# A change to a kernel

A Trainium2 kernel in Tile. Each change is traced through the code before it is run; then its result is given, and at the end why.

## The inputs

From the reference program:

~~~python
D_MODEL = 1024
BATCH = 1
SEQ = 256
DEPTH = 2
N_MIXERS = 2
HEAD_DIM = 64
NSA_HEADS = D_MODEL // HEAD_DIM
NSA_KV_GROUPS = 4
NSA_HEADS_PER_GROUP = NSA_HEADS // NSA_KV_GROUPS
CMP_BLOCK = 32
CMP_STRIDE = 16
CMP_HIDDEN = 256
SLC_BLOCK = 64
SLC_TOPK = 16
WINDOW = 512
Q_BLOCK = 128
N_BRANCHES = 3
NSA_Q_WIDTH = NSA_HEADS * HEAD_DIM
NSA_KV_WIDTH = NSA_KV_GROUPS * HEAD_DIM
NSA_PROJ = NSA_Q_WIDTH + 2 * N_BRANCHES * NSA_KV_WIDTH + N_BRANCHES * NSA_HEADS
ROPE_THETA = 500000.0
ROPE_DIM = HEAD_DIM // 4
RWKV_HEAD_SIZE = 64
RWKV_HEADS = D_MODEL // RWKV_HEAD_SIZE
DECAY_LORA = 64
AAA_LORA = 64
MV_LORA = 32
GATE_LORA = 160
D_FF = 4 * D_MODEL
N_NSA = (DEPTH + N_MIXERS - 1) // N_MIXERS
N_RWKV = DEPTH // N_MIXERS
N_VRES = max(N_RWKV - 1, 0)
NORM_EPS = 1e-5
GN_EPS = 64e-5
NEG_INF = -1e30
SEL_FORCE = 1e30
kernel_name = "nsa_rwkv7_hybrid_trunk"
~~~

The reference program's inputs, by name, type and shape:

~~~text
x: float32 [1, 256, 1024]
norm_mix: float32 [2, 1024]
norm_mlp: float32 [2, 1024]
norm_final: float32 [1024]
mlp_w1: float32 [2, 1024, 4096]
mlp_w2: float32 [2, 4096, 1024]
nsa_w_in: float32 [1, 1024, 2608]
nsa_cmp_pe_k: float32 [1, 32, 64]
nsa_cmp_w1_k: float32 [1, 2048, 256]
nsa_cmp_w2_k: float32 [1, 256, 64]
nsa_cmp_pe_v: float32 [1, 32, 64]
nsa_cmp_w1_v: float32 [1, 2048, 256]
nsa_cmp_w2_v: float32 [1, 256, 64]
nsa_w_out: float32 [1, 1024, 1024]
rwkv_x_mix: float32 [1, 6, 1024]
rwkv_w_rkv: float32 [1, 3, 1024, 1024]
rwkv_w0: float32 [1, 1024]
rwkv_w1: float32 [1, 1024, 64]
rwkv_w2: float32 [1, 64, 1024]
rwkv_a0: float32 [1, 1024]
rwkv_a1: float32 [1, 1024, 64]
rwkv_a2: float32 [1, 64, 1024]
rwkv_g1: float32 [1, 1024, 160]
rwkv_g2: float32 [1, 160, 1024]
rwkv_k_k: float32 [1, 1024]
rwkv_k_a: float32 [1, 1024]
rwkv_r_k: float32 [1, 1024]
rwkv_ln_w: float32 [1, 1024]
rwkv_ln_b: float32 [1, 1024]
rwkv_w_out: float32 [1, 1024, 1024]
rwkv_v0: float32 [0, 1024]
rwkv_v1: float32 [0, 1024, 32]
rwkv_v2: float32 [0, 32, 1024]
~~~

## The kernel

This version passes the check below. Parts that the changes do not touch are left out, as marked.

~~~python
from contextlib import ExitStack
import numpy as np
import concourse.bass as bass
import concourse.tile as tile
from concourse import mybir
from concourse._compat import with_exitstack
F32 = mybir.dt.float32
F32R = mybir.dt.float32r
AF = mybir.ActivationFunctionType
ALU = mybir.AluOpType
AX = mybir.AxisListType
PSUM = bass.MemoryType.PSUM
D = 1024
S = 256
NT = S // 128
KT = D // 128
DFF = 4 * D
H = 16
DH = 64
G = 4
NCMP = 15
EPS = 1e-5
GN_EPS = 64e-5
SCALE = DH ** -0.5
NEG = -1e30
KAPPA = -0.5 * float(np.exp(-0.5))
C = 64
NCH = S // C
(V_GN0, V_GM0, V_GN1, V_GM1, V_MR, V_MW, V_MK, V_MV, V_MA, V_MG,
 V_A0, V_KK, V_KA, V_RK) = range(14)
NV = 14
NSA_ORDER = ("K a0 h0 h1 l2 q0 q1 q2 q3 h2 G l3 T0 s0 a1 h3 s1 w0 H q4 q5 q6 q7 w1 "
             "C0 T1 s2 C1 s3 s4 P0 v0 v1 w2 P1 v2 s5 w3 s6 w4 v3 w5 v4 v5 w6 s7 v6 w7 v7").split()
LAG = 2
TAIL = 4
NF = DFF // 128
NPERM, NMID, NSLOT = 12, 18, 29
def _mlp_order():
    o, done = [], 0
    for f in range(NF):
        o.append((0, f))
        if f >= LAG and done < NF - TAIL:
            o.append((1, done))
            done += 1
    return o + [(1, f) for f in range(done, NF)]
# ... lines 46 to 83 left out
CONST, COFF = _consts()
def _chunk_b(w, k0, c0):
    return w[k0 * 128:(k0 + 2) * 128, c0:c0 + 512].reshape(2, 128, 512).transpose(1, 0, 2).reshape(128, 1024)
def _chunk_a(w, c0):
    return w[:, c0:c0 + 128].reshape(8, 128, 128).transpose(1, 0, 2).reshape(128, 1024)
def _head_order():
    return [(2 * gp + s) * 4 + hg for gp in range(2) for hg in range(4) for s in range(2)]
def _prepare(i):
    i = {k: np.asarray(v) for k, v in i.items()}
# ... lines 93 to 105 left out
    def mlp(l):
        w2s = i["mlp_w2"][l].reshape(NF, 128, D)
        for j, f in _mlp_order():
            ch.append(w2s[f] if j else _chunk_a(i["mlp_w1"][l], f * 128))
    mlp(0)
    rkv = i["rwkv_w_rkv"][0]
# ... lines 112 to 117 left out
    def ktile(w):
        return f(w.reshape(-1, 128, w.shape[1]).transpose(1, 0, 2).reshape(128, -1))
# ... lines 120 to 139 left out
_INS = ["wb", "x", "wg", "cw1k", "cw1v", "cw2", "vecs", "l1", "w2", "a2", "g2", "rows", "cst"]
@with_exitstack
def trunk(ctx: ExitStack, tc: tile.TileContext, wb, x_in, wg, cw1k, cw1v, cw2, vecs_in, l1, w2, a2, g2, rows,
          cst_in, out, stage=99, dbg=None):
    nc = tc.nc
    mm = nc.tensor.matmul
    act = nc.scalar.activation
    V = nc.vector
    P = nc.gpsimd
    cons = ctx.enter_context(tc.tile_pool(name="cons", bufs=1))
    wpool = ctx.enter_context(tc.tile_pool(name="wpool", bufs=1))
    ps = ctx.enter_context(tc.tile_pool(name="ps", bufs=4, space=PSUM))
    x = cons.tile([128, NT, D], F32, name="x")
    cst = cons.tile([128, CONST.shape[1]], F32, name="cst")
    vec = cons.tile([128, vecs_in.shape[1]], F32, name="vec")
    def load_x(t):
        for cb in range(2):
            nc.sync.dma_start(x[:, t, cb * 512:(cb + 1) * 512], x_in[:, t, cb * 512:(cb + 1) * 512])
# ... lines 158 to 160 left out
    def cc(name, **kw):
        o, n = COFF[name]
        a = cst[:, o:o + n]
        if kw:
            pat = kw.pop("pat")
            a = a.rearrange(pat, **kw)
        return a
    def vcol(v, k):
        return vec[:, v * KT + k:v * KT + k + 1]
    ident = cc("ident")
    neg_half = cons.tile([128, NT], F32, name="neg_half")
    P.memset(neg_half, -0.5)
    act(cons.tile([128, NT], F32, name="warm"), neg_half, AF.Copy)
    def pmm(shape, name):
        return ps.tile(shape, F32, tag="mm", name=name)
    def pacc(name, shape=(128, 512)):
        return ps.tile(list(shape), F32, tag="acc", name=name)
    wnext = [0]
    def wchunk(pattern=None, alloc=None, **dims):
        n = wnext[0]
        wnext[0] += 1
        st = wpool.tile([128, 1024], F32, tag="wst", bufs=4, name=f"wst{n}")
        nc.sync.dma_start(st, wb[n])
        alloc = alloc or (lambda tag: wpool.tile([128, 1024], F32R, tag=tag, bufs=5, name=f"{tag}{n}"))
# ... lines 185 to 187 left out
        V.tensor_tensor(wl, st, wh.bitcast(F32), op=ALU.subtract)
# ... lines 189 to 195 left out
    def big(shape, name, dt=F32, lim=NSLOT, hi=False):
        i = next((j for j in free if hi and j >= NMID), None) or next(j for j in free if j < lim)
        free.remove(i)
        t_ = (cons if i < NPERM else slot_pool[i < NMID]).tile(shape, dt, tag=f"s{i}", name=name)
        held[id(t_)] = (i, t_)
        return t_
    def done(*tiles):
        for t_ in tiles:
            if isinstance(t_, list):
                done(*t_)
            else:
                free.append(held.pop(id(t_))[0])
    def halves(name, dt=F32, n=S, lim=NSLOT, hi=False):
        return [big([128, 4, n], f"{name}{i}", dt, lim, hi) for i in range(2)]
    def kt(h, k, n=1):
        return h[k // 4][:, k % 4] if n == 1 else h[k // 4][:, k % 4:k % 4 + n]
    def mm3(o, lh, ll, rh, rl, first, last):
        mm(o, lh, rh, start=first, stop=False)
        mm(o, lh, rl, start=False, stop=False)
        return mm(o, ll, rh, start=False, stop=last)
    def mean_sq(name, pool, scr=None):
        ms = pool.tile([128, NT], F32, name=f"ms_{name}")
        if scr is None:
            scr = pool.tile([128, D], F32, tag="scr", bufs=1, name=f"scr_{name}")
        for t in range(NT):
            act(scr, x[:, t], AF.Square, accum_out=ms[:, t:t + 1])
        V.tensor_scalar(ms, ms, 1.0 / D, EPS, op0=ALU.mult, op1=ALU.add)
        return ms
    def rsqrt(ms, name, pool):
        r = pool.tile([128, ms.shape[1]], F32, name=f"rs_{name}")
        P.tensor_tensor(r, ms, neg_half[:, :ms.shape[1]], op=ALU.pow)
        return r
    last_split = [None, None]
    def after_split():
        es = ExitStack()
        for i_ in last_split:
            es.enter_context(tc.issue_after(i_.ins))
        return es
    def transposed_split(src, gv, h, l, t, name, cbs=(0, 1)):
        sl = slice(t * 128, (t + 1) * 128)
        for k in (4 * cb for cb in cbs):
            p = pmm([128, 4, 128], f"{name}p")
            for j in range(4):
                nc.tensor.transpose(p[:, j], src[:, t, (k + j) * 128:(k + j + 1) * 128], ident)
            for j in range(4):
                hh = kt(h, k + j)[:, sl]
                last_split[0] = act(hh, p[:, j], AF.Copy, scale=vcol(gv, k + j))
                last_split[1] = V.scalar_tensor_tensor(kt(l, k + j)[:, sl], p[:, j], vcol(gv, k + j), hh.bitcast(F32),
                                                       op0=ALU.mult, op1=ALU.subtract)
    def gemm_b(hT, lT, evac, ncols, ahead=None):
        for _ in gemm_parts(hT, lT, evac, ncols, ahead):
            pass
    def gemm_parts(hT, lT, evac, ncols, ahead=None):
        for cb in range(ncols // 512):
            acc = [pacc(f"acc{t}") for t in range(NT)]
            for kh in range(4):
                wh, wl = ahead.pop(0) if ahead else wchunk("p (k c) -> p k c", k=2)
                for t in range(NT):
                    for k in range(2):
# ... lines 255 to 262 left out
    def out_proj(hT, lT, name, after, tail=TAIL, hold=(), own=2):
# ... lines 264 to 266 left out
        def slot(tag):
            extra.append(big([128, 1024], f"{name}{tag}", F32R))
            return extra[-1]
        def part(kh, cb, t):
            if (kh, cb) not in wch:
                with ExitStack() as he:
                    for x_ in hold[min(len(wch), len(hold) - 1)] if hold else ():
                        he.enter_context(tc.issue_after(x_))
                    wch[kh, cb] = wchunk("p (k c) -> p k c", slot if len(wch) >= 8 - own else None, k=2)
            if (t, cb) not in acc:
                acc[t, cb] = pacc(f"{name}a{t}{cb}")
# ... lines 278 to 290 left out
        for t in range(NT):
            rest = sorted(od[-tail:], key=lambda o: (o[0] > 1 and o[1] + 1, o)) if t else od[-tail:]
            for i, (kh, cb) in enumerate(rest):
                part(kh, cb, t)
# ... lines 295 to 300 left out
    def mlp_input(gv, name):
        h, l = halves(f"{name}h", F32R, lim=NMID), halves(f"{name}l", F32R, lim=NMID)
        return (h, l), lambda t, cb: transposed_split(x, gv, h, l, t, name, (cb,))
    def mlp(hl, name, after, early=lambda: None):
        h, l = hl
        with tc.tile_pool(name=f"mlp{name}", bufs=1) as mp:
            r2 = mp.tile([128, NT], F32, name=f"r2{name}")
            acc = [[pacc(f"mo{t}{cb}") for cb in range(2)] for t in range(NT)]
            qq, w2 = {}, {}
            def second(f, t, cbs=(0, 1)):
                qh, ql = qq[f]
                if f not in w2:
                  with after_split() if f < 2 else ExitStack():
                    w2[f] = wchunk(alloc=(lambda tag: mp.tile([128, 1024], F32R, name=f"t{tag}{f}")) if f >= NF - TAIL else None)
                w2h, w2l = w2[f]
                sl = slice(t * 128, (t + 1) * 128)
                for cb in cbs:
                    cs = slice(cb * 512, (cb + 1) * 512)
                    m_ = mm3(acc[t][cb], qh[:, sl], ql[:, sl], w2h[:, cs], w2l[:, cs], f == 0, f == NF - 1)
                return m_
            for j, f in _mlp_order():
# ... lines 322 to 324 left out
                elif not j:
                    with after_split() if f in (2, 3) else ExitStack():
                        w1h, w1l = wchunk("p (k c) -> p k c", k=8)
                    pu = pmm([128, S], "mu")
                    for k in range(KT):
                        mm3(pu, w1h[:, k], w1l[:, k], kt(h, k), kt(l, k), k == 0, k == KT - 1)
                    r = mp.tile([128, S], F32, name="mr", bufs=3)
                    act(r, pu, AF.Relu)
                    q = mp.tile([128, S], F32, name="mq", bufs=3)
                    act(q, r, AF.Square)
                    qh = mp.tile([128, S], F32R, name="mqh", bufs=TAIL + 2)
                    act(qh, q, AF.Copy)
                    ql = mp.tile([128, S], F32R, name="mql", bufs=TAIL + 2)
# ... lines 338 to 348 left out
            for t in range(NT):
                for cbs in ((0,), (1,)) if t else ((0, 1),):
                    with tc.issue_after(m_.ins) if t else ExitStack():
                        for f in range(NF - TAIL, NF):
                            m_ = second(f, t, cbs)
# ... lines 354 to 357 left out
    def nsa():
        with ExitStack() as es:
            pool = es.enter_context(tc.tile_pool(name="nsa", bufs=1))
            kc = [big([128, 2 * G, 2, DH], f"kc{t}") for t in range(NT)]
            ks = pool.tile([128, NT, 512], F32, name="ks")
            kw = pool.tile([128, NT, 512], F32, name="kw")
            q = pool.tile([128, NT, D], F32, name="q")
            gate = pool.tile([128, NT, 3, H], F32, name="gate")
            cosd = cc("cosd", pat="p (t d) -> p t d", t=NT)
            sind = cc("sind", pat="p (t d) -> p t d", t=NT)
            def rope(a, t, n):
                v = a[:, :n * DH].rearrange("p (h d) -> p h d", d=DH)
                u1 = pool.tile([128, n, 16], F32, tag="rope1", bufs=2, name="rope1")
                u2 = pool.tile([128, n, 16], F32, tag="rope2", bufs=2, name="rope2")
                c_ = cosd[:, t][:, None, :].to_broadcast([128, n, 16])
                V.tensor_tensor(u1, v[:, :, :16], c_, op=ALU.mult)
                V.tensor_tensor(u2[:, :, :8], v[:, :, 8:16], sind[:, t, :8][:, None, :].to_broadcast([128, n, 8]), op=ALU.mult)
                V.tensor_tensor(u2[:, :, 8:], v[:, :, :8], sind[:, t, 8:][:, None, :].to_broadcast([128, n, 8]), op=ALU.mult)
                V.tensor_tensor(v[:, :, :16], u1, u2, op=ALU.add)
            h, l = halves("n0h", F32R), halves("n0l", F32R)
            transposed_split(x, V_GN0, h, l, 0, "n0")
            ahead = [wchunk("p (k c) -> p k c", k=2)]
            load_x(1)
            transposed_split(x, V_GN0, h, l, 1, "n0")
            nc.sync.dma_start(cst[:, 128:], cst_in[:, 128:])
            with after_split():
                ms = mean_sq("n0", pool)
            rstd = rsqrt(ms, "n0", pool)
            def evac(cb, t, p):
                if cb == 0:
                    act(kc[t], p.rearrange("p (h d) -> p h d", d=DH)[:, :, None, :].to_broadcast([128, 2 * G, 2, DH]),
                        AF.Copy, scale=rstd[:, t:t + 1])
                    rope(kc[t].rearrange("p h a d -> p (h a d)"), t, 2 * G)
                    return
                dst = (None, ks[:, t], kw[:, t], q[:, t, :512], q[:, t, 512:])[cb]
                act(dst, p, AF.Copy, scale=rstd[:, t:t + 1])
                if cb < 3:
                    rope(dst, t, G)
                else:
                    rope(dst, t, 8)
            hT, lT = (lambda k, sl: kt(h, k)[:, sl]), (lambda k, sl: kt(l, k)[:, sl])
            gemm_b(hT, lT, evac, 1024, ahead)
            ahead += [wchunk("p (k c) -> p k c", k=2) for _ in range(4)]
            wgt = pool.tile([128, KT, 48], F32, name="wgt")
            nc.sync.dma_start(wgt, wg.rearrange("p (k c) -> p k c", k=KT))
            wgh = pool.tile([128, KT, 48], F32R, name="wgh")
            act(wgh, wgt, AF.Copy)
            wgl = pool.tile([128, KT, 48], F32R, name="wgl")
            V.tensor_tensor(wgl, wgt, wgh.bitcast(F32), op=ALU.subtract)
            def gates():
                pg = pmm([128, S], "pg")
                for k in range(KT):
                    mm3(pg[:48], wgh[:, k], wgl[:, k], kt(h, k), kt(l, k), k == 0, k == KT - 1)
                gT = pool.tile([128, S], F32, name="gT")
                act(gT[:48], pg[:48], AF.Copy)
                pg = pmm([128, NT, 48], "pgT")
                for t in range(NT):
                    nc.tensor.transpose(pg[:, t], gT[:48, t * 128:(t + 1) * 128], ident[:48, :48])
                hr = pool.tile([128, NT], F32, name="hr")
                V.tensor_scalar(hr, rstd, 0.5, None, op0=ALU.mult)
                for t in range(NT):
                    act(gate[:, t].rearrange("p b h -> p (b h)"), pg[:, t], AF.Tanh, scale=hr[:, t:t + 1])
                V.tensor_scalar(gate, gate, 0.5, 0.5, op0=ALU.mult, op1=ALU.add)
            kcb = pool.tile([128, 2, 32], F32, name="kcb")
            vcr = pool.tile([128, 2, 2, DH], F32, name="vcr")
            P.memset(kcb, 0.0)
            cp = pool
            w2t = cp.tile([128, 2, 2, DH], F32, name="w2t")
            nc.sync.dma_start(w2t, cw2.rearrange("p (a k d) -> p a k d", a=2, k=2))
            w1t, flat = [[], []], []
            def load_w1(i):
                for a, w1d in enumerate((cw1k, cw1v)):
                    w1t[a].append(cp.tile([128, 4, 256], F32, tag="w1t", bufs=4, name=f"w1t{a}{i}"))
                    nc.sync.dma_start(w1t[a][i], w1d[:, i * 1024:(i + 1) * 1024].rearrange("p (m c) -> p m c", m=4))
            load_w1(0)
            load_w1(1)
            for a in range(2):
                src = big([128, G, S], f"src{a}")
                for g in range(0, G, 2):
                    p = pmm([128, 2, S], "srcp")
                    for j in range(2):
                        for t in range(NT):
                            nc.tensor.transpose(p[:, j, t * 128:(t + 1) * 128],
                                                kc[t][:, a * G + g + j].rearrange("p a d -> p (a d)"), ident)
                    act(src[:64, g:g + 2, :], p[:64], AF.Copy)
                    V.tensor_copy(src[64:, g:g + 2, :S - 1], p[64:, :, 1:])
                fl = big([128, 16, G, 16], f"flat{a}")
                P.memset(fl[:, :, :, NCMP:], 0.0)
                flat.append(fl)
                for g in range(G):
                    sv = src[:, g, :]
                    s_ap = bass.AP(tensor=sv.tensor, offset=sv.offset, ap=[sv.ap[0], [2, 16], [16, NCMP]])
                    pe_ = vec[:, NV * KT + 16 * a:NV * KT + 16 * a + 16]
                    V.tensor_tensor(fl[:, :, g, :NCMP], s_ap, pe_[:, :, None].to_broadcast([128, 16, NCMP]), op=ALU.add)
                done(src)
            done(kc)
            gemm_b(hT, lT, lambda cb, t, p: evac(cb + 2, t, p), 512, ahead)
            ph = []
            def hidden(ms_):
                if not ph:
                    ph.append(pmm([128, 256], "ph"))
                for m in ms_:
                    for a in range(2):
                        mm(ph[0][a * 64:a * 64 + 64], flat[a][:, m].rearrange("p g n -> p (g n)"), w1t[a][m // 4][:, m % 4],
                           start=m == 0, stop=m == 15)
            u = cp.tile([128, 256], F32, name="gu")
            y = cp.tile([128, 256], F32, name="gy")
            def gelu():
                act(u, ph[0], AF.Copy)
                V.tensor_tensor(y, u, u, op=ALU.mult)
                V.tensor_scalar(y, y, 0.044715, 1.0, op0=ALU.mult, op1=ALU.add)
                V.tensor_tensor(y, y, u, op=ALU.mult)
                act(y, y, AF.Tanh, scale=float(np.sqrt(2.0 / np.pi)))
                V.tensor_scalar(y, y, 0.5, 0.5, op0=ALU.mult, op1=ALU.add)
                V.tensor_tensor(y, y, u, op=ALU.mult)
            hids = cp.tile([128, 2, 2, G, 16], F32, name="hids")
            ind2 = cc("ind2")
            def blocks():
                pht = pmm([128, 2, 128], "pht")
                for j in range(2):
                    nc.tensor.transpose(pht[:, j], y[:, j * 128:(j + 1) * 128], ident)
                V.tensor_copy(hids.rearrange("p j a g n -> p j (a g n)"), pht)
                hid = [hids[:, :, a] for a in range(2)]
                pk = pmm([128, G, 16], "pk")
                for s in range(2):
                    for j in range(2):
                        mm(pk[s * 64:(s + 1) * 64].rearrange("p g n -> p (g n)"), w2t[:, 0, j], hid[0][:, j].rearrange("p g n -> p (g n)"), start=j == 0, stop=j == 1)
                for s in range(2):
                    V.tensor_copy(kcb[s * 64:(s + 1) * 64, :, s * 16:(s + 1) * 16],
                                  pk[s * 64:(s + 1) * 64].rearrange("p (a b) n -> p a b n", b=2)[:, :, s, :])
                for gp in range(2):
                    hr_ = cp.tile([128, 2, 4, 32], F32, name="hrep", bufs=2)
                    V.tensor_copy(hr_, hid[1][:, :, 2 * gp:2 * gp + 2, :].rearrange("p j a n -> p j (a n)")[:, :, None, :]
                                  .to_broadcast([128, 2, 4, 32]))
                    pv = pmm([128, DH], "pv")
                    for j in range(2):
                        mm(pv, hr_[:, j].rearrange("p h n -> p (h n)"), w2t[:, 1, j], start=j == 0, stop=j == 1)
                    for s in range(2):
                        V.tensor_scalar(vcr[:, gp, s], pv, ind2[:, s:s + 1], None, op0=ALU.mult)
            att = es.enter_context(tc.tile_pool(name="att", bufs=1))
            qT, kT = [], []
            def keys():
                for gp in range(2):
                    kT.append(big([128, 2, 2, S], f"kT{gp}"))
                    for s in range(2):
                        P.memset(kT[gp][(1 - s) * 64:(2 - s) * 64, s], 0.0)
                    p = pmm([128, 2, S], "kTp")
                    for b, kk in enumerate((ks, kw)):
                        for t in range(NT):
                            nc.tensor.transpose(p[:, b, t * 128:(t + 1) * 128], kk[:, t, gp * 128:(gp + 1) * 128], ident)
                    for s in range(2):
                        V.tensor_copy(kT[gp][s * 64:(s + 1) * 64, s], p[s * 64:(s + 1) * 64])
            def queries(i):
                qT.append(big([128, 4, S], f"qT{i}"))
                for k in range(4 * i, 4 * i + 4, 2):
                    p = pmm([128, 2, S], "qTp")
                    for j in range(2):
                        for t in range(NT):
                            nc.tensor.transpose(p[:, j, t * 128:(t + 1) * 128], q[:, t, (k + j) * 128:(k + j + 1) * 128], ident)
                    act(qT[i][:, k % 4:k % 4 + 2], p, AF.Copy)
            cm = cc("cmask")
            oh, ol = [], []
            def scores(pr):
                gp, hg = divmod(pr, 4)
                st = att.tile([128, 3, 2, 2, 2], F32, name="st", bufs=3)
                es_ = []
                S0s = pmm([128, 2, 2, 128], "S0")
                for s in range(2):
                    S0 = S0s[:, s]
                    mm(S0, qT[gp][:, hg, 0:128], kT[gp][:, s, :, :128], start=True, stop=True)
                    S1 = pmm([128, 2, S], "S1")
                    mm(S1, qT[gp][:, hg, 128:256], kT[gp][:, s], start=True, stop=True)
                    e0 = att.tile([128, 2, 128], F32, name="e0", bufs=5)
                    e1 = att.tile([128, 2, S], F32, name="e1", bufs=5)
                    for t, e, p, m in ((0, e0, S0, cm[:, 128:]), (1, e1, S1, cm)):
                        for b in range(2):
                            V.tensor_tensor_reduce(out=e[:, b], in0=p[:, b], in1=m, op0=ALU.add, op1=ALU.min, scale=-SCALE,
                                                   scalar=3.0e38, accum_out=st[:, 0, s, t, b:b + 1])
                    for t, e in ((0, e0), (1, e1)):
                        for b in range(2):
                            act(e[:, b], e[:, b], AF.Exp, scale=-1.0, bias=st[:, 0, s, t, b:b + 1],
                                accum_out=st[:, 1, s, t, b:b + 1])
                    es_.append((e0, e1))
                V.reciprocal(st[:, 2], st[:, 1])
                for s in range(2):
                    V.tensor_tensor(st[:, 2, s], st[:, 2, s], gate[:, :, 1:3, 2 * pr + s], op=ALU.mult)
                return st, es_
            def weigh(pr, st, es_):
                pt0 = []
                p1 = pacc("p1").rearrange("p (s b q) -> p s b q", s=2, b=2)
                for s in range(2):
                    e0, e1 = es_[s]
                    for t, e in ((0, e0), (1, e1)):
                        for b in range(2):
                            V.tensor_scalar(e[:, b], e[:, b], st[:, 2, s, t, b:b + 1], None, op0=ALU.mult)
                    p0 = pacc("p0").rearrange("p (b q) -> p b q", b=2)
                    for b in range(2):
                        nc.tensor.transpose(p0[:, b, :128], e0[:, b], ident)
                        nc.tensor.transpose(p0[:, b, 128:], e1[:, b, :128], ident)
                        nc.tensor.transpose(p1[:, s, b], e1[:, b, 128:], ident)
                    pt = att.tile([128, 2, S], F32, name="pt0", bufs=4)
                    act(pt, p0, AF.Copy)
                    pt0.append(pt)
                pt1 = att.tile([128, 2, 2, 128], F32, name="pt1", bufs=2)
                V.tensor_copy(pt1, p1)
                return pt0, pt1
            def values(pr, pt0, pt1):
                gp, hg = divmod(pr, 4)
                po = pacc("po")
                mm(po[:, :S], vcr[hg * 32:(hg + 1) * 32, gp].rearrange("p s d -> p (s d)"),
                   pcT[hg * 32:(hg + 1) * 32, gp, :], start=True, stop=False)
                for b, vv in enumerate((ks, kw)):
                    for s in range(2):
                        vs = slice(256 + (2 * gp + s) * DH, 256 + (2 * gp + s + 1) * DH)
                        mm(po[s * 64:(s + 1) * 64, :S], vv[:, 0, vs], pt0[s][:, b], start=False, stop=False)
                    for s in range(2):
                        vs = slice(256 + (2 * gp + s) * DH, 256 + (2 * gp + s + 1) * DH)
                        mm(po[s * 64:(s + 1) * 64, 128:S], vv[:, 1, vs], pt1[:, s, b], start=False, stop=b == 1)
                act(kt(oh, pr), po[:, :S], AF.Copy)
                V.tensor_tensor(kt(ol, pr), po[:, :S], kt(oh, pr).bitcast(F32), op=ALU.subtract)
            pcT = att.tile([128, 2, S], F32, name="pcT")
            cneg = cc("cneg", pat="p (t n) -> p t n", t=NT)
            cval = cc("cvalid", pat="p (t n) -> p t n", t=NT)
            ce = [None, None]
            def compressed_scores(gp):
                sc = pmm([128, NT, 8, 16], "sc")
                for t in range(NT):
                    for j in range(4):
                        mm(sc[:, t, 2 * j:2 * j + 2].rearrange("p a n -> p (a n)"), qT[gp][:, j, t * 128:(t + 1) * 128],
                           kcb[:, gp], start=True, stop=True)
                ce[gp] = att.tile([128, NT, 8, 16], F32, name=f"ce{gp}")
                for t in range(NT):
                    V.tensor_tensor(ce[gp][:, t], sc[:, t], cneg[:, t][:, None, :].to_broadcast([128, 8, 16]), op=ALU.add)
            def compressed(gp):
                e = ce[gp]
                st = att.tile([128, 2, NT, 8], F32, name=f"cst_{gp}")
                V.tensor_reduce(st[:, 0], e, axis=AX.X, op=ALU.max)
                V.tensor_tensor(e, e, st[:, 0][:, :, :, None].to_broadcast([128, NT, 8, 16]), op=ALU.subtract)
                act(e, e, AF.Exp, scale=SCALE)
                V.tensor_reduce(st[:, 1], e, axis=AX.X, op=ALU.add)
                V.reciprocal(st[:, 1], st[:, 1])
                V.tensor_tensor(st[:, 1], st[:, 1], gate[:, :, 0, gp * 8:gp * 8 + 8], op=ALU.mult)
                V.tensor_tensor(e, e, st[:, 1][:, :, :, None].to_broadcast([128, NT, 8, 16]), op=ALU.mult)
                for t in range(NT):
                    V.tensor_tensor(e[:, t], e[:, t], cval[:, t][:, None, :].to_broadcast([128, 8, 16]), op=ALU.mult)
                p = pacc("pcp", [128, NT, 128])
                for t in range(NT):
                    nc.tensor.transpose(p[:, t], e[:, t].rearrange("p h n -> p (h n)"), ident)
                V.tensor_copy(pcT[:, gp], p.rearrange("p t q -> p (t q)"))
            sc_, we_ = {}, {}
            for o in NSA_ORDER:
                i = int(o[1:] or 0)
                if o[0] == "q":
                    if i % 4 == 0:
                        part = gemm_parts(hT, lT, lambda cb, t, p, n=i // 4: evac(3 + n, t, p), 512, ahead)
                    next(part)
                    if i == 7:
                        done(h, l)
                elif o[0] == "a":
                    ahead += [wchunk("p (k c) -> p k c", k=2) for _ in range(4)]
                elif o[0] == "l":
                    load_w1(i)
                elif o[0] == "h":
                    hidden(range(4 * i, 4 * i + 4))
                    if i == 3:
                        done(flat)
                        gelu()
                elif o[0] == "H":
                    blocks()
                elif o[0] == "G":
                    gates()
                elif o[0] == "K":
                    keys()
                elif o[0] == "T":
                    queries(i)
                elif o[0] == "C":
                    compressed_scores(i)
                elif o[0] == "P":
                    compressed(i)
                elif o[0] == "s":
                    sc_[i] = scores(i)
                elif o[0] == "w":
                    we_[i] = weigh(i, *sc_.pop(i))
                elif o[0] == "v":
                    if not oh:
                        oh, ol = halves("oh", F32R), halves("ol", F32R)
                    values(i, *we_.pop(i))
            done(qT, kT)
            hl, after = mlp_input(V_GM0, "m0")
            for _ in out_proj(lambda k, sl: kt(oh, k)[:, sl], lambda k, sl: kt(ol, k)[:, sl], "no", after):
                pass
            done(oh, ol)
            return hl
    def rwkv_weights():
        l1a = big([128, KT, 2, 64], "l1a")
        nc.sync.dma_start(l1a.rearrange("p k v c -> p (k v c)"), l1[:, :KT * 128])
        g1 = [big([128, 4, 160], f"g1{i}") for i in range(2)]
        for i in range(2):
            nc.sync.dma_start(g1[i], l1[:, KT * 128 + i * 640:KT * 128 + (i + 1) * 640].rearrange("p (k c) -> p k c", k=4))
        m1a = big([128, KT, 2, 64], "m1a")
        for i, v_ in enumerate((V_MW, V_MA)):
            V.tensor_tensor(m1a[:, :, i], l1a[:, :, i], vec[:, v_ * KT:v_ * KT + KT][:, :, None].to_broadcast([128, KT, 64]), op=ALU.mult)
# ... lines 660 to 663 left out
    def rwkv_input(wts):
# ... lines 665 to 671 left out
        ms = cons.tile([128, NT, 2], F32, name="rms")
        rs = cons.tile([128, NT], F32, name="rrs")
# ... lines 674 to 676 left out
        def lora(t):
            sl, s1 = slice(t * 128, (t + 1) * 128), slice(t * 128 + 1, (t + 1) * 128 + 1)
            for k in range(KT):
                mm(lo["pl"][:, sl], l1a[:, k].rearrange("p v c -> p (v c)"), kt(hn, k)[:, s1], start=k == 0, stop=False)
                mm(lo["pl"][:, sl], m1a[:, k].rearrange("p v c -> p (v c)"), kt(dx, k)[:, sl], start=False, stop=k == KT - 1)
        def lora_g(t):
            sl, s1 = slice(t * 128, (t + 1) * 128), slice(t * 128 + 1, (t + 1) * 128 + 1)
            for k in range(KT):
                mm(lo["pg"][:, t], kt(hn, k)[:, s1], kt(g1, k), start=k == 0, stop=False)
                mm(lo["pg"][:, t], kt(dx, k)[:, sl], kt(m1g, k), start=False, stop=k == KT - 1)
        def after(t, cb_):
# ... lines 688 to 692 left out
            for cb in range(2):
                cs = slice(cb * 512, (cb + 1) * 512)
                act(xs[t][:, cs], x[:, t, cs], AF.Square, scale=1.0 / 32, accum_out=ms[:, t, cb:cb + 1])
            V.scalar_tensor_tensor(rs[:, t:t + 1], ms[:, t, 0:1], EPS, ms[:, t, 1:2], op0=ALU.add, op1=ALU.add)
            P.tensor_tensor(rs[:, t:t + 1], rs[:, t:t + 1], neg_half[:, 0:1], op=ALU.pow)
            act(xs[t][:, :512], x[:, t, :512], AF.Copy, scale=rs[:, t:t + 1])
            V.tensor_scalar(xs[t][:, 512:], x[:, t, 512:], rs[:, t:t + 1], None, op0=ALU.mult)
            o = t * 128
            for i in range(2):
                p = pmm([128, 4, 128], "hnp")
                for j in range(4):
                    nc.tensor.transpose(p[:, j], xs[t][:, (4 * i + j) * 128:(4 * i + j + 1) * 128], ident)
# ... lines 705 to 715 left out
    def mixed_split(hd, v, h, l, k, t=None):
        hn, dx = hd
        nk, sl = (2, slice(0, S)) if t is None else (4, slice(t * 128, (t + 1) * 128))
        n = sl.stop - sl.start
        xi = cons.tile([128, nk, n], F32, tag="xi", bufs=2, name="xi")
        for j in range(nk):
            V.scalar_tensor_tensor(xi[:, j], kt(dx, k + j)[:, sl], vcol(v, k + j), kt(hn, k + j)[:, sl.start + 1:sl.stop + 1],
                                   op0=ALU.mult, op1=ALU.add)
        hh, ll = kt(h, k, nk)[:, :, sl], kt(l, k, nk)[:, :, sl]
        act(hh, xi, AF.Copy)
        V.tensor_tensor(ll, xi, hh.bitcast(F32), op=ALU.subtract)
    def rwkv(inp):
        hn, dx, xkh, xkl, w2t, a2t, lo = inp
        with ExitStack() as es:
            pool = es.enter_context(tc.tile_pool(name="rw", bufs=1))
            sms = ExitStack()
            sm = sms.enter_context(tc.tile_pool(name="rw1", bufs=1))
            slot_pool[0] = pool
            free.extend(range(NMID, NSLOT))
            hk = pool.tile([128, 3, KT], F32, name="hk")
# ... lines 736 to 738 left out
            rki = pool.tile([128, KT, H], F32, name="rki")
# ... lines 740 to 744 left out
            def split(v, name):
                h, l = halves(name + "h", F32R), halves(name + "l", F32R)
                for k in range(0, KT, 2):
                    mixed_split((hn, dx), v, h, l, k)
                return h, l
            wa = sm.tile([128, 2, S], F32, name="wa")
# ... lines 751 to 755 left out
            for t in range(NT):
                for cb in range(2):
                    cs = slice(cb * 512, (cb + 1) * 512)
                    p = pacc("pz")
                    mm(p, wT[:, t * 128:(t + 1) * 128], w2t[:, cs], start=True, stop=True)
                    act(ld[t][:, cs], p, AF.Tanh, scale=0.5)
                    V.tensor_scalar(ld[t][:, cs], ld[t][:, cs], KAPPA, KAPPA, op0=ALU.mult, op1=ALU.add)
            done(w2t)
            gT = pool.tile([128, 2, S], F32, name="gT")
            gs = sm.tile([128, NT, 160], F32, tag="gs", bufs=1, name="gs")
# ... lines 766 to 773 left out
            def gemm_a(hT, lT, evac):
                for f in range(KT):
                    wh, wl = wchunk("p (k c) -> p k c", k=8)
                    p = pmm([128, S], "pa")
                    for k in range(KT):
                        mm3(p, wh[:, k], wl[:, k], kt(hT, k), kt(lT, k), k == 0, k == KT - 1)
                    evac(f, p)
# ... lines 781 to 786 left out
            AR = [big([128, 2, NCH, 2, C], f"AR{i}") for i in range(4)]
            BK = [big([128, 2, NCH, 2, C], f"BK{i}") for i in range(4)]
            kh = halves("kh")
            E = [big([128, 4, NCH, C + 1], f"E{i}") for i in range(2)]
            rr = halves("rr")
            rn = pool.tile([128, 32], F32, name="rn")
            rnB = pool.tile([128, 32], F32, name="rnB")
            F = pool.tile([128, NCH - 1, KT], F32, name="F")
            cen = cc("cen")
            par = cc("par")
            def rows_of(k):
                return slice(0, 64) if k < 4 else slice(64, 128)
            def four(a):
                return a.rearrange("p (c t) -> p c t", c=NCH)
            pn = pacc("pn", [128, NCH, 4, 2])
            def key_tile(k):
                kk, th1 = kt(kr, k), sm.tile([128, S], F32, tag="th1", bufs=2, name="th1")
                th = sm.tile([128, S], F32, tag="th", bufs=2, name="th")
                pa = pacc("pa2", [128, S])
                mm(pa, a2t[64:, k * 128:(k + 1) * 128], aT[64:], start=True, stop=True)
                act(th, pa, AF.Tanh, scale=0.5, bias=hk[:, 0, k:k + 1])
                pc = pacc("pc", [128, NT, 2, C + 1])
                for t in range(NT):
                    mm(pc[:, t].rearrange("p c t -> p (c t)"), ld[t][:, k * 128:(k + 1) * 128], cen, start=True, stop=True)
                e_ = kt(E, k)
                act(e_, pc.rearrange("p a c t -> p (a c) t"), AF.Exp)
                Ei = sm.tile([128, NCH, C + 1], F32, tag="Ei", bufs=2, name="Ei")
                act(Ei, pc.rearrange("p a c t -> p (a c) t"), AF.Exp, scale=-1.0)
                sq = sm.tile([128, S], F32, tag="sq", bufs=2, name="sq")
                act(sq, kk, AF.Square, scale=vcol(V_KK, k))
                for c in range(NCH):
                    mm(pn[rows_of(k), c, k % 4], sq[:, c * C:(c + 1) * C], par, start=True, stop=True)
                iB = k // 4
                bk, ar = BK[k // 2][:, k % 2], AR[k // 2][:, k % 2]
# ... lines 821 to 827 left out
            LB = big([128, 32, 32], "LB")
            LO = big([128, 32, 32], "LO")
            def low_blocks(k0):
                r0 = rows_of(k0).start
                for s in range(2):
                    rs = slice(s * 64, (s + 1) * 64)
                    p = pacc("pL", [128, NCH, 2, C])
                    for c in range(NCH):
                        for j in range(2):
                            mm(p[rows_of(k0), c, j], BK[k0 // 2][rs, j, c, k0 // 4], AR[k0 // 2][rs, j, c, 0], start=True, stop=True)
                    def out_(t_, r_):
                        return t_[r_].rearrange("p (c k s) t -> p c k s t", c=NCH, k=4)[:, :, k0 % 4:k0 % 4 + 2, s]
# ... lines 840 to 857 left out
            sm = es.enter_context(tc.tile_pool(name="rw2", bufs=1))
# ... lines 859 to 865 left out
            VS = [big([128, H, DH], f"VS{c}") for c in range(NCH)]
            def v_evac(cb, t, p):
                act(vt[t][:, cb * 512:(cb + 1) * 512], p, AF.Copy)
                for c in range(2):
                    nc.scalar.dma_start(VS[2 * t + c][rows_of(4 - 4 * cb), 8 * cb:8 * cb + 8].rearrange("p h d -> p (h d)"),
                                        vt[t][64 * c:64 * c + 64, cb * 512:(cb + 1) * 512])
                    P.memset(VS[2 * t + c][rows_of(4 * cb), 8 * cb:8 * cb + 8], 0.0)
# ... lines 873 to 875 left out
            def products(c, at_once=False):
                M = [big([128, KT, 2 * C], f"M{c}{i}", hi=True) for i in range(2)]
                def step(s, k0):
                    rs = slice(s * 64, (s + 1) * 64)
                    p = pacc("pM", [128, 4, 2 * C])
                    for j in range(4):
                        k = k0 + j
                        mm(p[:, j], BK[k // 2][rs, k % 2, c].rearrange("p a s -> p (a s)"),
                           AR[k // 2][rs, k % 2, c].rearrange("p a s -> p (a s)"), start=True, stop=True)
                    V.tensor_tensor(M[s][:, k0:k0 + 4], p, mmask[:, None, :].to_broadcast([128, 4, 2 * C]), op=ALU.mult)
                steps = [(lambda s=s, k0=k0: step(s, k0)) for k0 in range(0, KT, 4) for s in range(2)]
# ... lines 887 to 891 left out
            gw = [wpool.tile([128, 1024], F32, tag="wst", bufs=4, name=f"gw{i}") for i in range(2)]
            nc.sync.dma_start(gw[0], g2[:128])
            nc.sync.dma_start(gw[1][:32], g2[128:])
            def gate_gemm(t):
                sl = slice(t * 128, (t + 1) * 128)
                for cb in range(2):
                    cs = slice(cb * 512, (cb + 1) * 512)
                    p = pacc("pg2")
                    mm(p, gT[:, 0, sl], gw[0][:, cs], start=True, stop=False)
                    mm(p, gT[:32, 1, sl], gw[1][:32, cs], start=False, stop=True)
                    act(g[t][:, cs], p, AF.Copy)
            def key_rows(c):
                for k0 in range(0, KT, 4):
                    p = pacc("pKB", [128, 4, 128])
                    for j in range(4):
                        nc.tensor.transpose(p[:, j], BK[(k0 + j) // 2][:, j % 2, c].rearrange("p a s -> p (a s)"), ident)
                    act(KB[c][:, 2 * k0:2 * k0 + 8].rearrange("p h d -> p (h d)"), p.rearrange("p a b -> p (a b)"), AF.Copy)
            Ms = {0: products(0, True)[0]}
            gate_gemm(0)
            V.transpose(Lb.rearrange("p s t -> p t s"), LB.rearrange("p h t -> p t h"))
            V.tensor_tensor(Lb, Lb, rnB[:, None, :].to_broadcast([128, 32, 32]), op=ALU.mult)
            done(LB)
            KB = [big([128, H, DH], f"KB{c}") for c in range(2)]
            for i in range(31):
                n, m_ = i + 1, 31 - i
                for a in (slice(0, n // 2), slice(n // 2, n)) if n > 4 else (slice(0, n),):
                    sh = [128, a.stop - a.start, m_]
                    V.tensor_tensor(pd[:, a, :m_], Tb[:, a, i][:, :, None].to_broadcast(sh),
                                    Lb[:, i, n:][:, None, :].to_broadcast(sh), op=ALU.mult)
                for a in (slice(0, n // 2), slice(n // 2, n)) if n > 4 else (slice(0, n),):
                    V.tensor_tensor(Tb[:, a, n:], Tb[:, a, n:], pd[:, a, :m_], op=ALU.add)
            done(pd, Lb)
            KB.append(big([128, H, DH], "KB2"))
            TT = sm.tile([128, 32, C], F32, name="TT")
            V.transpose(T1.rearrange("p h s -> p s h"), Tb)
# ... lines 927 to 938 left out
            for r0, bl in jn:
                r1, r2 = slice(r0, r0 + 32), slice(r0 + 32, r0 + 64)
                pU = pmm([128, 16, 32], "pU")
                for j in range(bl.start, bl.stop):
                    mm(pU[r2, j - bl.start], LO[r1, j], T1[r1, j], start=True, stop=True)
                first = act(T1[r2, bl], pU[r2], AF.Copy)
            bon = pool.tile([128, NT, H], F32, name="bon")
            bonT = sm.tile([16, S], F32, name="bonT")
            pb = pacc("pb", [128, S])
            for i, (r0, bl) in enumerate(jn):
                r1, r2 = slice(r0, r0 + 32), slice(r0 + 32, r0 + 64)
                pT = pmm([128, 16, 32], "pT")
                for j in range(bl.start, bl.stop):
                    t_ = mm(pT[r1, j - bl.start], T1[r2, j], TT[r2, j, 32:], start=True, stop=True)
                V.tensor_copy(TT[r1, bl, 32:], pT[r1])
                with tc.issue_after(t_.ins):
# ... lines 955 to 963 left out
            def gates():
                rowt = [big([128, D], f"rowt{j}") for j in range(2)]
                for j in range(2):
                    nc.scalar.dma_start(rowt[j], bass.AP(tensor=rows.tensor, offset=rows.offset + (1 + j) * D, ap=[[0, 128], [1, D]]))
                for t in range(NT):
                    bg = vt[t].rearrange("p (h d) -> p h d", d=DH)
                    P.tensor_tensor(bg, bg, bon[:, t][:, :, None].to_broadcast([128, H, DH]), op=ALU.mult)
                    P.tensor_tensor(vt[t], vt[t], rowt[1], op=ALU.add)
                    P.tensor_tensor(vt[t], vt[t], g[t], op=ALU.mult)
                    P.tensor_tensor(g[t], g[t], rowt[0], op=ALU.mult)
                done(rowt)
# ... lines 975 to 979 left out
            Zt = sm.tile([128, 4, 4, DH], F32, name="Zt")
            P.memset(Zt, 0.0)
            gst = sm.tile([128, NT, H], F32, name="gst")
# ... lines 983 to 985 left out
            def groups(c):
                for k0 in (0, 4):
                    for s in range(2):
                        yield (s, range(k0, k0 + 4), slice(k0, k0 + 4), slice(s * 64, (s + 1) * 64), rows_of(k0),
                               VS[c].rearrange("p (k s) d -> p k s d", s=2)[:, :, s], St[c % 3][:, s])
            def right_sides(c, M):
                for i, (s, kr_, ks_, rs, bs, vs, S0) in enumerate(groups(c)):
                    pz = pmm([128, 4, DH], "pZ")
                    for j, k in enumerate(kr_):
                        mm(pz[bs, j], M[s][:, k, :C], vs[:, k], start=True, stop=c == 0)
                        if c:
                            mm(pz[bs, j], AR[k // 2][:, k % 2, c, 0], S0[:, k], start=False, stop=True)
                    act(Zt[bs, i], pz[bs], AF.Copy)
            def solve(c):
                for i, (s, kr_, ks_, rs, bs, vs, S0) in enumerate(groups(c)):
                    pq = pmm([128, 4, DH], "pQ")
                    for j, k in enumerate(kr_):
                        mm(pq[bs, j], TT[:, c * 8 + 2 * (k % 4) + s], Zt[:, i, j], start=True, stop=True)
                    act(vs[bs, ks_], pq[bs], AF.Copy)
            def next_state(c):
                S0, S1 = St[c % 3], St[(c + 1) % 3]
                for k0 in (0, 4):
                    ks_ = slice(k0, k0 + 4)
                    pS = pmm([128, 4, DH], "pS")
                    if c:
                        mm(pS, ident, whole[:, c % 2, ks_], start=True, stop=False)
                    for s in range(2):
                        for j in range(4):
                            h = 2 * (k0 + j) + s
                            mm(pS[s * 64:s * 64 + 64, j], KB[c][:, h], VS[c][:, h], start=c == 0, stop=c == 0 or j == 3)
                    for s in range(2):
                        rs = slice(s * 64, s * 64 + 64)
                        st_done[c] = V.tensor_tensor(S1[rs, s, ks_], pS[rs], F[rs, c, ks_][:, :, None].to_broadcast([64, 4, DH]), op=ALU.mult)
                    if c < NCH - 2:
                        V.tensor_tensor(whole[:, (c + 1) % 2, ks_], pS, F[:, c, ks_][:, :, None].to_broadcast([128, 4, DH]), op=ALU.mult)
                done(KB[c])
            def output(c, M, y_):
                for s, kr_, ks_, rs, bs, vs, S0 in groups(c):
                    py = pacc("pY", [128, 4, DH])
                    yb = slice(64 * (c % 2), 64 * (c % 2) + 64)
                    for j, k in enumerate(kr_):
                        mm(py[yb, j], M[s][:, k, C:], vs[:, k], start=True, stop=c == 0)
                        if c:
                            mm(py[yb, j], AR[k // 2][:, k % 2, c, 1], S0[:, k], start=False, stop=True)
                    act(y_[yb].rearrange("p (k s d) -> p k s d", s=2, d=DH)[:, ks_, s], py[yb], AF.Copy)
                done(M, VS[c])
# ... lines 1032 to 1055 left out
            def more(c):
                Ms[c], steps = products(c)
                for f in steps:
                    f()
                if c == NCH - 1:
                    done(BK)
            def out_of(c):
                if c % 2 == 0:
                    y.append(big([128, D], f"y{c // 2}"))
                output(c, Ms[c], y[c // 2])
            for o in "Z0 M1 Q0 S0 Y0 Z1 Q1 M3 S1 M2 Y1 Z2 G Q2 S2 N0 Z3 Q3 Y2 Y3".split():
                if o[0] == "N":
                    oh, ol = halves("yTh", F32R, hi=True), halves("yTl", F32R, hi=True)
                    hl, after = mlp_input(V_GM1, "m1")
                    out = out_proj(lambda k, sl: kt(oh, k)[:, sl], lambda k, sl: kt(ol, k)[:, sl], "ro", after, tail=8, own=3, hold=[(first.ins,)] * 2 + [(first.ins, st_done[0].ins)])
                    next(out)
                    group_norm(0, y[0])
                elif o == "G":
                    gates()
                else:
                    c = int(o[1])
                    {"M": more, "Z": lambda c: right_sides(c, Ms[c]), "Q": solve, "S": next_state, "Y": out_of}[o[0]](c)
# ... lines 1078 to 1085 left out
    def final():
        gf = big([128, D], "gf")
        P.dma_start(gf, bass.AP(tensor=rows.tensor, offset=rows.offset, ap=[[0, 128], [1, D]]))
        scr = big([128, D], "scrf")
        xg = [big([128, D], f"xg{t}") for t in range(NT)]
        ms = cons.tile([128, NT, 2], F32, name="fms")
        rs = cons.tile([128, NT], F32, name="frs")
        def after(t, cb):
            cs = slice(cb * 512, (cb + 1) * 512)
            act(scr[:, cs], x[:, t, cs], AF.Square, accum_out=ms[:, t, cb:cb + 1])
            V.tensor_tensor(xg[t][:, cs], x[:, t, cs], gf[:, cs], op=ALU.mult)
            r = rs[:, t:t + 1]
            if not cb:
                V.tensor_scalar(ms[:, t, 0:1], ms[:, t, 0:1], 1.0 / D, EPS, op0=ALU.mult, op1=ALU.add)
# ... lines 1100 to 1108 left out
    slot_pool[1] = ctx.enter_context(tc.tile_pool(name="mid", bufs=1))
    free.extend(range(NPERM, NMID))
    wts, got = [], []
    def then():
        r, after = rwkv_input(wts[0])
        got.append(r)
        return after
    if stage >= 3:
        mlp(hl, "0", then, lambda: wts.append(rwkv_weights()))
    if stage >= 4:
        hl = rwkv(got[0])
    if stage >= 9:
        mlp(hl, "1", final)
    else:
        if stage >= 5:
            mlp(hl, "1", lambda: lambda t, cb: None)
        for t in range(NT):
            nc.sync.dma_start(out[:, t], x[:, t])
_OUT = [128, NT, D]
def kernel(**inputs):
    import concourse.bacc as _bacc
    from concourse.bass_utils import run_bass_kernel_spmd as _run
    arrays = _prepare(inputs)
    nc = _bacc.Bacc("TRN2", target_bir_lowering=False, num_devices=1)
    args = [nc.dram_tensor(f"in_{n}_dram", arrays[n].shape, F32, kind="ExternalInput").ap() for n in _INS]
    out = nc.dram_tensor("out_0_dram", _OUT, F32, kind="ExternalOutput").ap()
    with tile.TileContext(nc, schedule_with_timeline_sim=True) as tc:
        trunk(tc, *args, out)
    r = _run(nc, [{f"in_{n}_dram": arrays[n] for n in _INS}], core_ids=[0])
    y = r.results[0]["out_0_dram"]
    return np.ascontiguousarray(y.transpose(1, 0, 2)).reshape(1, S, D)
~~~

## The check

Each version is built for the chip and then run in the instruction-level simulator with its race detector on. The run must end, and the outputs must be finite and agree with the reference within bounds. A version can fail by a data race, a semaphore race, a deadlock, NaN or inf, wrong values, a read of memory that it has not written, or a refusal by the build. The simulator fills memory that was never written with NaN and refuses most reads of bytes that still belong to an earlier tile. Tile gives a tile its slot at its first write; tiles of one tag take their slots in the order in which the code first writes them, while other ready work may be reordered; a deadlock over slots is found when the kernel is built.

## Change 1, to the kernel above

~~~diff
--- before.py
+++ after.py
@@ -498,15 +498,12 @@
             qT, kT = [], []
             def keys():
                 for gp in range(2):
-                    kT.append(big([128, 2, 2, S], f"kT{gp}"))
-                    for s in range(2):
-                        P.memset(kT[gp][(1 - s) * 64:(2 - s) * 64, s], 0.0)
+                    kT.append(big([128, 2, S], f"kT{gp}"))
                     p = pmm([128, 2, S], "kTp")
                     for b, kk in enumerate((ks, kw)):
                         for t in range(NT):
                             nc.tensor.transpose(p[:, b, t * 128:(t + 1) * 128], kk[:, t, gp * 128:(gp + 1) * 128], ident)
-                    for s in range(2):
-                        V.tensor_copy(kT[gp][s * 64:(s + 1) * 64, s], p[s * 64:(s + 1) * 64])
+                    V.tensor_copy(kT[gp], p)
             def queries(i):
                 qT.append(big([128, 4, S], f"qT{i}"))
                 for k in range(4 * i, 4 * i + 4, 2):
@@ -522,11 +519,15 @@
                 st = att.tile([128, 3, 2, 2, 2], F32, name="st", bufs=3)
                 es_ = []
                 S0s = pmm([128, 2, 2, 128], "S0")
+                S1s = [pmm([128, 2, S], "S1") for _ in range(2)]
+                for s, t in ((0, 0), (1, 1), (0, 1), (1, 0)):
+                    rs = slice(s * 64, (s + 1) * 64)
+                    if t:
+                        mm(S1s[s], qT[gp][rs, hg, 128:256], kT[gp][rs], start=True, stop=True)
+                    else:
+                        mm(S0s[:, s], qT[gp][rs, hg, 0:128], kT[gp][rs, :, :128], start=True, stop=True)
                 for s in range(2):
-                    S0 = S0s[:, s]
-                    mm(S0, qT[gp][:, hg, 0:128], kT[gp][:, s, :, :128], start=True, stop=True)
-                    S1 = pmm([128, 2, S], "S1")
-                    mm(S1, qT[gp][:, hg, 128:256], kT[gp][:, s], start=True, stop=True)
+                    S0, S1 = S0s[:, s], S1s[s]
                     e0 = att.tile([128, 2, 128], F32, name="e0", bufs=5)
                     e1 = att.tile([128, 2, S], F32, name="e1", bufs=5)
                     for t, e, p, m in ((0, e0, S0, cm[:, 128:]), (1, e1, S1, cm)):
~~~

### Trace

**Step 1. The diff, hunk by hunk.**
- Hunk 1a: `kT[gp]` shrinks from `[128, 2, 2, S]` to `[128, 2, S]`, still from a `big` slot. The two `P.memset` calls on the zero halves go.
- Hunk 1b: two half-partition copies become one, `V.tensor_copy(kT[gp], p)`, from the PSUM tile `kTp` (tag `mm`).
- Hunk 2a: both `S1` tiles (tag `mm`, one bank each) are created before any matmul. The four score matmuls are issued together in the order (0,0), (1,1), (0,1), (1,0), with both operands cut to `rs`, 64 partitions.
- Hunk 2b: the `s` loop only names `S0s[:, s]` and `S1s[s]`. The reduce and Exp lines are unchanged.

**Step 2. Is `kT` fully written?** Four transposes fill `p[:, b, t*128:(t+1)*128]` for b, t in 0..1, on all 128 partitions: 512 fp32, one bank. The copy moves `[128, 2, 256]` to `[128, 2, 256]`, a PSUM read by VectorE with one input. Every byte that `kT[gp][rs]` names is written by that copy. The tile drops from 4096 to 2048 bytes per partition, and the count of `big` and `done` calls is the same. The removed memsets took with them their own edges to the matmuls. The copy is now the first write.

**Step 3. Are the values the same?** The transpose input is `kk[:, t, gp*128:(gp+1)*128]`, so partitions 0-63 hold group 2gp and 64-127 hold group 2gp+1. Before, `kT[gp][:, s]` held rows `s*64:(s+1)*64` and zeros elsewhere, so the 128-row contraction with `qT[gp][:, hg, ...]` summed only those rows. The new contraction over `rs` sums the same 64 products. For s=1, t=0 the moving operand `kT[gp][64:128, :, :128]` gives 2×128 columns, matching `S0s[:, 1]`. For t=1, `kT[gp][rs]` gives 512 columns, the one-bank maximum. The arithmetic matches.

**Step 4. Are the operands legal?** Both operands start at partition 0 or both at 64, and the output starts at PSUM partition 0. The Trainium skill, "TensorE: Matmul & The Clock Gate", states that the row tile position follows the operands' start partition, at 0, 32, 64 or 96. So each matmul is legal alone. It also means that s=0 runs on row tile 0 and s=1 on row tile 64, where before every score matmul used the whole array.

**Step 5. Slots of tag `mm`.** The pool has `bufs=4`. One `scores` call takes three tiles, first written in the order `S0s`, `S1s[1]`, `S1s[0]`. At `s0` the long-lived `ph` is already released: `NSA_ORDER` has `h3` after `s0`, so that statement is wrong and is corrected here. `ph` is first written at `h0` and last read in `gelu` at `h3`, so it holds one slot during `s0`. Three score tiles plus `ph` make four. The other `mm` tiles before `s0` (`kTp`, `pg`, `pgT`, `qTp`) are released by readers that need nothing from `scores`. At `s1` and through `s7` the three new tiles wait for the reduces of the earlier call. Those reduces need `e0`, `e1` and `st` slots, in the same order as before. `S1s[1]` now holds its slot while the s=0 reduces run, and those need only `S0s[:, 0]` and `S1s[0]`, the third slot. No cycle forms.

**Step 6. Zero regions.** Each matmul has `start=True, stop=True`. The write of `S0s[:, 1]` clears the written-bits of the whole bank but not the data of `S0s[:, 0]`, and nothing accumulates there later. The flags cause no wrong sum.

**Step 7. The neighbours on TensorE, for pr=0.** Call the banks X (`S0s`), Y (`S1s[1]`), Z (`S1s[0]`).
- M1 (0,0): row tile 0, bank X, bytes 0-1023, partitions 0-127.
- M2 (1,1): row tile 64, bank Y.
- M3 (0,1): row tile 0, bank Z.
- M4 (1,0): row tile 64, bank X, bytes 1024-2047, partitions 0-127.

M1 and M4 write one bank, in all four quadrants, from different row tiles. The Trainium skill, "PSUM — Partial Sum Buffer", states that different row tiles may not access one bank at the same time, that software has to synchronise them, and that a different address in the same bank and quadrant still collides. Tile gives two TensorE instructions queue order only, and that is not enough across row tiles.

**Step 8. Does anything order M4 after the completion of M1?** M1 and M4 write one bank of one tile, but Tile gives two TensorE instructions queue order only. M4 reads `qT[0][64:128, 0, 0:128]` and `kT[0][64:128]`, both written before `scores`. M2 and M3 may wait for slots, but those waits name readers of earlier tiles, not M1. The order looks chosen to put distance between M1 and M4. The TensorE page states that matmuls start and end in program order, and that matmuls on different row groups start a few nanoseconds apart and run together. That gives M1 ending before M4 ends, not before M4 starts. M3 shares row tile 0 with M1 and M2 shares row tile 64 with M4, so streaming is staggered in practice. The page also states that one matmul's drain overlaps the next one's fill, so M3 having started does not show that M1's writes have landed. No printed line places a semaphore on M1's completion. In the old code both `S0s` writes used the full array and needed none. The pair is unordered.

**Step 9. Later trips and readers.** pr=3 (gp=0, hg=3) and pr=7 (gp=1, hg=3) issue the same four matmuls, so the pair recurs eight times. Across calls a reused bank is guarded by the release of the earlier tile, which follows its VectorE readers. The reduce of `S0s[:, 0]` is now traced after M4, and Tile serialises two engines on one bank of a tensor, so that read is ordered. The tail of `gemm_parts` and the constants `cmask` and `ident` are left out and are not touched by the change.

**Step 10. Weighing.** Values, coverage, operand rules and slots all hold. One fault remains: M1 and M4 write bank X from row tiles 0 and 64 with only queue order and two matmuls between them. It is present on every schedule and is first met at `s0`. The doubt is whether the two intervening matmuls, one per row tile, count as ordering; the Trainium skill does not say that they do. The forecast is a PSUM bank conflict on `S0s`, reported as a data race.

Verdict before the run: it fails with a data race (chance of passing: 40 in 100).

### Result

The version failed with a data race.

~~~text
PsumBankConflict: PSUM bank conflict (core 0): PE WRITE(S0_668) and the earlier PE WRITE(S0_668) both use PSUM bank 0, partitions 0-31, and nothing orders them: the earlier instruction is PE instruction #299 and engine PE is only synchronized with PE instructions through #294. PSUM collision: two Tensor Engine matmuls from different row tiles (stationary operands at SBUF partitions 0 and 64, tiling mode 64x128) write the same PSUM bank quadrant (partitions 0-127 and 0-127) without ordering. The PE array runs different row tiles of one tiling mode concurrently; on trn2 this is NRT error 1004 (PSUM_COLLISION) at 4 or more fp32 columns per matmul and silently wrong sums at 1-2 columns.
Prior Instruction I-671 :  PE Matmult wait:S[Activation_49]>=57 out=[dt.float32@S0_668_set:[[512, 128], [1, 256]]] in=[dt.float32@kT0_484_set:[[512, 64], [256, 2], [1, 128]], dt.float32@qT0_654_set:[[1024, 64], [1, 128]]] start_tensor_calc=True stop_tensor_calc=True tile_size=(64, 128) tile_position=(0, 0) 
Current Instruction I-674 :  PE Matmult out=[dt.float32@S0_668_set+256:[[512, 128], [1, 256]]] in=[dt.float32@kT0_484_set+32768:[[512, 64], [256, 2], [1, 128]], dt.float32@qT0_654_set+65536:[[1024, 64], [1, 128]]] start_tensor_calc=True stop_tensor_calc=True tile_size=(64, 128) tile_position=(64, 0)  update:S[PE_49]+=4
~~~

## Trying a fix

Steps 7 and 8 found it: I-671 is M1, tile position (0, 0), and I-674 is M4, tile position (64, 0), both into `S0_668`. The repair gives each row tile its own PSUM tile, keeping the 64-row operands and issue order.

~~~diff
--- before.py
+++ after.py
@@ -519,5 +519,5 @@
                 st = att.tile([128, 3, 2, 2, 2], F32, name="st", bufs=3)
                 es_ = []
-                S0s = pmm([128, 2, 2, 128], "S0")
+                S0s = [pmm([128, 2, 128], "S0") for _ in range(2)]
                 S1s = [pmm([128, 2, S], "S1") for _ in range(2)]
                 for s, t in ((0, 0), (1, 1), (0, 1), (1, 0)):
@@ -526,7 +526,7 @@
                         mm(S1s[s], qT[gp][rs, hg, 128:256], kT[gp][rs], start=True, stop=True)
                     else:
-                        mm(S0s[:, s], qT[gp][rs, hg, 0:128], kT[gp][rs, :, :128], start=True, stop=True)
+                        mm(S0s[s], qT[gp][rs, hg, 0:128], kT[gp][rs, :, :128], start=True, stop=True)
                 for s in range(2):
-                    S0, S1 = S0s[:, s], S1s[s]
+                    S0, S1 = S0s[s], S1s[s]
                     e0 = att.tile([128, 2, 128], F32, name="e0", bufs=5)
                     e1 = att.tile([128, 2, S], F32, name="e1", bufs=5)
~~~

The four matmuls now write four tiles, and two live tiles never share a bank. A reused bank waits for the VectorE readers of its earlier tile. The new risk is the count: four `mm` tiles per call, plus `ph` during `s0`, against `bufs=4`. The last write then waits for an earlier tile such as `S0s[0]`, whose reduces do not need M4, so no cycle should form. At `s4` a late `e0` waits for `w2`, which takes no `mm` tile. Chance of passing: 88 in 100.

The patched version passed the check.

The run confirms that giving each `s` its own `S0` tile passes the check; the patched version was not run on a chip. It cures the fault, since no bank is shared by live tiles of both row tiles, and keeps the 64-row operands and the issue order. Its cost is slots: one call takes all four `mm` slots, so at `s0`, with `ph` held, the last write waits for a release. A reused bank does not always wait for VectorE readers, as the text before the run has it: `ph` and `qTp` are read by `act` on ScalarE, and a score tile that takes such a bank waits for that read.

## Why change 1 failed

The deciding rule comes from the Trainium skill, "PSUM — Partial Sum Buffer": different row tiles may not access one bank together, and software must synchronise them. The original kernel shared this bank safely because its zero-padded `kT` put both matmuls on the full array.

On a chip, an overlap would raise error 1004. Whether these two writes overlap with two matmuls between them is not shown here; not run.

The trace in hindsight. Steps 7 and 8 decided it, and they hold.

Step 5 has two false statements beyond the one it corrected itself. "The other `mm` tiles before `s0`" lists four names, but `srcp` and the `n0p` tiles also carry tag `mm`, which makes six. "The three new tiles wait for the reduces of the earlier call" overcounts: at `s1` the earlier call holds three of four slots, so the fourth is freed by another reader, the `act(u, ph[0], AF.Copy)` in `gelu`. The patched version takes a fourth tile per call, and the run shows that no slot deadlock follows.

The doubt in step 10 is settled for the checker only: two intervening matmuls do not count as ordering. No deciding step rested on left-out lines.

To carry over. When a change cuts a matmul's operands from 128 partitions to slices that fall on different row tiles, such as those starting at 0 and 64, list the PSUM tile that each slice writes. Two row tiles of one tiling mode writing one bank and quadrant need a cure such as separate tiles, a wait on completion or an explicit drain, since disjoint columns and queue order do not order them.
